# A change to a kernel

A Trainium2 kernel in raw Bass for eight cores. Each change is traced through the code before it is run; then its result is given, and at the end why.

## The inputs

From the reference program:

~~~python
D_MODEL = 1024
BATCH = 1
SEQ = 1024
DEPTH = 2
CHUNK = 64
HEAD_DIM = 64
A_HEADS = 8
A_LEFT_CHUNKS = 8
A_MAX_REL = 256
B_Q_HEADS = 8
B_KV_HEADS = 2
B_GROUP = B_Q_HEADS // B_KV_HEADS
B_WINDOW = 128
B_LEFT_CHUNKS = B_WINDOW // CHUNK - 1
ROPE_THETA = 10000.0
RMS_EPS = 1e-6
WIDTH_A = A_HEADS * HEAD_DIM
WIDTH_B = B_Q_HEADS * HEAD_DIM
KV_WIDTH_B = B_KV_HEADS * HEAD_DIM
SPLITS = (WIDTH_A, WIDTH_A, WIDTH_A, WIDTH_A, WIDTH_B, KV_WIDTH_B, KV_WIDTH_B, WIDTH_B, D_MODEL, D_MODEL)
D_IN = sum(SPLITS)
kernel_name = "hybrid_chunked_relbias_swa_sink_gated_merge"
_drawn_inputs = setup_inputs
def setup_inputs(seed: int = 0) -> dict:
    key = jax.random.key(seed)
    ks = jax.random.split(key, 10)
    x = jax.random.normal(ks[0], (BATCH, SEQ, D_MODEL), jnp.float32)
    offsets = jax.random.randint(ks[1], (BATCH,), 0, 100000, dtype=jnp.int32)
    positions = offsets[:, None] + jnp.arange(SEQ, dtype=jnp.int32)[None, :]
    norm_g = 1.0 + 0.05 * jax.random.normal(ks[2], (DEPTH, D_MODEL), jnp.float32)
    w_in = jax.random.normal(ks[3], (DEPTH, D_MODEL, D_IN), jnp.float32) * D_MODEL ** -0.5
    rel_bias = 0.5 * jax.random.normal(ks[4], (DEPTH, A_HEADS, 2 * A_MAX_REL + 1), jnp.float32)
    sinks = 0.5 * jax.random.normal(ks[5], (DEPTH, B_Q_HEADS), jnp.float32)
    w_a_out = jax.random.normal(ks[6], (DEPTH, WIDTH_A, D_MODEL), jnp.float32) * WIDTH_A ** -0.5
    w_b_out = jax.random.normal(ks[7], (DEPTH, WIDTH_B, D_MODEL), jnp.float32) * WIDTH_B ** -0.5
    w_out = jax.random.normal(ks[8], (DEPTH, D_MODEL, D_MODEL), jnp.float32) * D_MODEL ** -0.5
    final_g = 1.0 + 0.05 * jax.random.normal(ks[9], (D_MODEL,), jnp.float32)
    return {"x": x, "positions": positions, "norm_g": norm_g, "w_in": w_in,
            "rel_bias": rel_bias, "sinks": sinks, "w_a_out": w_a_out,
            "w_b_out": w_b_out, "w_out": w_out, "final_g": final_g}
def setup_inputs(seed=0):
    import zlib
    import numpy as np
    out = dict(_drawn_inputs(seed))
    spreads = {}
    factors = {'norm_g': 6.359, 'sinks': 8.0}
    for name, (base, spread) in spreads.items():
        noise = np.random.default_rng([zlib.crc32(name.encode()), seed]).standard_normal(out[name].shape)
        drawn = base * np.exp(spread * noise) if base else spread * noise
        out[name] = __import__('jax').numpy.asarray(drawn.astype(out[name].dtype))
    for name, factor in factors.items():
        out[name] = (out[name] * factor).astype(out[name].dtype)
    return out
~~~

## The kernel

This version passes the check below. Parts that the changes do not touch are left out, as marked.

~~~python
from collections import namedtuple
from contextlib import ExitStack
import concourse.bass as bass
import numpy as np
from concourse import mybir
F32 = mybir.dt.float32
F32R = mybir.dt.float32r
I32 = mybir.dt.int32
ACT = mybir.ActivationFunctionType
ALU = mybir.AluOpType
CORES = 8
P = 128
# ... lines 13 to 16 left out
HD = 64
# ... lines 18 to 20 left out
WIDTH = HEADS * HD
KV_HEADS = 2
KVW = KV_HEADS * HD
HALF = HD // 2
ROPE_THETA = 10000.0
EPS = 1e-6
SCALE = HD ** -0.5
# ... lines 28 to 38 left out
NA = 3
# ... lines 40 to 42 left out
ROOTS = [(0, [3], 1), (0, [4], 2), (0, [5], 3), (0, [6, 7], 5), (0, [0, 1, 2], 8),
# ... lines 44 to 53 left out
def plan_units():
    units = []
    for l in range(DEPTH):
        i = 0
        for which in "AB":
            for p in range(HP):
                for u in (range(2) if which == "A" else [None]):
                    for m in QT[l]:
                        keys = list(range(max(0, m - LEFT[which]), m + 1))
                        units.append(Unit(len(units), i, l, which, p, u, m, keys))
                        i += 1
    return units
UNITS = plan_units()
OF_LAYER = [[t for t in UNITS if t.l == l] for l in range(DEPTH)]
# ... lines 68 to 90 left out
    if n < 18:
        return n % 4
    if n < NW:
        return (2, 3, 4, 5, 0, 1)[(n - 18) % 6]
    if n < OUT1:
        return (n - NW) % SLOTS
    return SLOTS + n - OUT1 if n < OUT1 + 4 else n - OUT1 - 2
FORMER, held = {}, {}
for n in range(2 * NW):
    FORMER[n] = held.get(slot(n))
    held[slot(n)] = n
Piece = namedtuple("Piece", "n l kind a b blocks tiles")
PIECES, PN = [], {}
def add_piece(l, kind, a, b, blocks, tiles):
    PN[l, kind, a, b] = len(PIECES)
    PIECES.append(Piece(len(PIECES), l, kind, a, b, [W[(l, *x)] for x in blocks], tiles))
    return len(PIECES) - 1
def v_pieces(l, half, tiles):
    return [add_piece(l, "V", half, t, [("vA", 2 * half), ("vA", 2 * half + 1)], [t]) for t in tiles]
def k_pieces(l, p, parts=None):
    return [add_piece(l, "K", p, i, [("kA", p)], [None]) for i in parts or range(3 if l == 0 else 2)]
def q_pieces(p):
    return [add_piece(0, "Q", p, i, [("qA", p)], [None]) for i in range(2)]
def kv_pieces(l):
    return [add_piece(l, "KV", 0, a, [("kB", 0), ("vB", 0)], [a, a + 1]) for a in KBT[l][::2]]
def qb_pieces(l, half):
    tiles = ([3, 4], [5, 6], [7]) if l == 0 else ([7],)
    return [add_piece(l, "QB", half, i, [("qB", 2 * half), ("qB", 2 * half + 1)], ts) for i, ts in enumerate(tiles)]
def z_pieces(l):
    if l == 0:
        return [add_piece(0, "Z", b, i, [("zA", b) if b < 4 else ("zB", b - 4)], [None]) for b in range(8) for i in range(2)]
    return [add_piece(1, "Z2", f, 0, [("zA", 2 * f), ("zA", 2 * f + 1)] if f < 2 else
                      [("zB", 2 * f - 4), ("zB", 2 * f - 3)], [7]) for f in range(4)]
FILL = [{}, {}]
def spread(l, pieces, first, last):
    chunks = [(n, c) for n in pieces for c in range(KC * len(PIECES[n].tiles))]
    steps = last - first + 1
    for s in range(steps):
        some = chunks[len(chunks) * s // steps:len(chunks) * (s + 1) // steps]
        for n in sorted({n for n, _ in some}):
            of = [c for m, c in some if m == n]
            FILL[l].setdefault(first + s, []).append((n, of[0], of[-1] + 1))
# ... lines 133 to 143 stand in the diff
V_FIRST[1] = [n for t in HT[1] for half in range(2) for n in v_pieces(1, half, [t])]
QA = [add_piece(1, "QA", half, 0, [("qA", 2 * half), ("qA", 2 * half + 1)], [7]) for half in range(2)]
spread(1, QA, -2, -2)
spread(1, k_pieces(1, 0), -1, -1)
spread(1, k_pieces(1, 1), 0, 0)
spread(1, kv_pieces(1), 1, 1)
spread(1, qb_pieces(1, 0), 2, 2)
spread(1, k_pieces(1, 2), 2, 2)
spread(1, k_pieces(1, 3), 3, 3)
spread(1, qb_pieces(1, 1), 4, 4)
Z2 = z_pieces(1)
G2 = [add_piece(1, "G2", br, c, [("gAgB"[2 * br:2 * br + 2], 2 * c), ("gAgB"[2 * br:2 * br + 2], 2 * c + 1)], [7])
      for br in range(2) for c in range(4)]
for i, n in enumerate(Z2 + G2):
    spread(1, [n], 5 + i, 5 + i)
STAGED = ("KV", "QB", "QA", "Z2")
STEP0 = (-2, -2)
LAG_T, LAG_V, LAG_Y = 2, 3, 4
STEPS = [len(OF_LAYER[0]) + LAG_Y, len(OF_LAYER[1]) + LAG_Y + 2]
ENDS = {}
for l in range(DEPTH):
    for s, some in FILL[l].items():
        for n, _, c in some:
            if c == KC * len(PIECES[n].tiles):
                ENDS[n] = s
OUT_AT, latest = {}, [-99, -99]
for x in PIECES:
    if x.n in ENDS:
        latest[x.l] = OUT_AT[x.n] = max(latest[x.l], ENDS[x.n] + (x.kind in STAGED))
def rank(kinds):
    no, out = 0, {}
    for x in PIECES:
        if x.kind in kinds:
            no += 1
            out[x.n] = no
    return out
OUT_NO = rank(("V", "K", "Q", "KV", "QB", "QA", "Z"))
STAGE_NO, ROPE_NO = rank(STAGED), rank(("KV", "QB"))
KV_NO, G2_NO, Z2_NO = rank(("KV",)), rank(("G2",)), rank(("Z2",))
def staged_at(l, s):
    return [x.n for x in PIECES if x.l == l and x.kind in STAGED and ENDS.get(x.n) == s]
def out_at(l, s):
# ... lines 186 to 216 left out
for n in range(LOADS1, OUT1):
    LOAD_AT[1].setdefault(max(release_step(n), -1), []).append(n)
LOAD_AT[1][12] += range(OUT1, OUT1 + 4)
BIAS_BUFS = 3
BRANCH_ORDER = ((0, 0), (1, 0), (0, 1), (1, 1), (2, 0), (2, 1), (3, 0), (3, 1))
O_UNITS = ([(c, t) for c in range(4) for t in ([3, 4, 5], [6, 7])], [(c, [7]) for c in range(4)])
def last_unit(l, b):
    which, p = "AB"[b // HP], b % HP
    return [t for t in OF_LAYER[l] if t.which == which and t.p == p][-1].i
GATE_AT = [{}, {}]
for l in range(DEPTH):
    for b in range(2 * HP):
        z = OUT_AT[PN[0, "Z", b, 1]] if l == 0 else OUT_AT[PN[1, "Z2", b // 2, 0]]
        GATE_AT[l].setdefault(max(z + 1, last_unit(l, b) + LAG_Y), []).append(b)
def build(nc, x, positions, norm_g, weights, rel_bias, sinks, final_g, rope_freq, pad, out):
    ctx = ExitStack()
    with ctx:
        base = (nc.sbuf_base + 1023) // 1024 * 1024 - 512
        def at(name, shape, dt, kb):
            return nc.alloc_sbuf_tensor_at(name, shape, dt, offset=base + int(kb * 1024))
        def sem(name):
            return ctx.enter_context(nc.semaphore(name))
        def wait(eng, s, value):
            if value > 0:
                eng.wait_ge(s, value)
        hTb = [at(f"hTb{i}", [P, KC, NB], F32R, 20 * i) for i in range(2)]
        hTa = [at(f"hTa{i}", [P, KC, NA * P], F32R, 40 + 12 * i) for i in range(2)]
        h_f = [at(f"h_f{i}", [P, KC, NB], F32, 20 * i) for i in range(2)]
        w_hi = at("w_hi", [P, SLOTS, KC, P], F32R, 64)
        w_lo = at("w_lo", [P, SLOTS, KC, P], F32R, 112)
        w_raw = at("w_raw", [P, SLOTS, KC, P], F32, 112)
        wx_hi = at("wx_hi", [P, 4, KC, P], F32R, 40)
        wx_lo = at("wx_lo", [P, 4, KC, P], F32R, 156)
        wx_raw = at("wx_raw", [P, 4, KC, P], F32, 156)
        xt = at("xt", [P, ST, D], F32, 156)
        xr = at("xr", [P, NB // P, D], F32, 136)
        xs7 = at("xs7", [P, D], F32, 108)
        junk = [at("junk0", [P, 2, D], F32, 128), at("junk1", [P, 2, 256], F32, 60), at("junk2", [P, 2, 256], F32, 102)]
        table = at("table", [DEPTH * HEADS, TW], F32, 136)
        ext = at("ext", [DEPTH * HEADS, EXT], F32, 141)
        norm_row = [at("norm_row0", [P, D], F32, 96), at("norm_row1", [P, D], F32, 182)]
        k_st = [[[at(f"k0{q}{u}", [P, SEQ], F32R, (128, 160)[q] + 4 * u) for u in range(2)] for q in range(2)],
                [[at(f"k1{q}{u}", [P, NB], F32R, 40 + 5 * q + 2.5 * u) for u in range(2)] for q in range(HP)]]
# ... lines 260 to 266 stand in the diff
        vb_st = [at("vb0", [P, 6, KV_HEADS, 3, HD], F32R, 52), at("vb1", [P, 2, KV_HEADS, 3, HD], F32R, 183.5)]
        pt = [at(f"pt{i}", [P, 5, 2, P], F32R, 102 + 5 * i) for i in range(2)]
        ptb = [at(f"ptb{i}", [P, 2, 2, 2, P], F32R, 102 + 5 * i) for i in range(2)]
# ... lines 270 to 277 stand in the diff
        yg = [[at("yg_hi", [P, KC, NB], F32R, 136), at("yg_lo", [P, KC, NB], F32R, 156)],
              [hTb[0][:, :, 2 * P:3 * P], hTb[1][:, :, 0:P]]]
        mg = [[at("mg0_hi", [P, KC, NB], F32R, 40), at("mg0_lo", [P, KC, NB], F32R, 88)],
              [at("mg1_hi", [P, KC, P], F32R, 144), at("mg1_lo", [P, KC, P], F32R, 148)]]
        gate = [at(f"gate{i}", [P, NB], F32, 188 + 2.5 * i) for i in range(2)]
        merged = [at("merged0", [P, NB], F32, 193), at("merged1", [P, NB], F32, 60)]
        y1, z_row, merged_row = [h_f[0][:, :, i * P:i * P + P] for i in (0, 1, 3)]
        gate_row = [h_f[1][:, :, i * P:i * P + P] for i in (1, 2)]
        g_row = at("g_row", [P, D], F32, 60)
        y_fin = at("y_fin", [P, D], F32, 188)
        corner = at("corner", [P, 2, CHUNK], F32, 195.5)
        pad_bc = at("pad_bc", [P, SEQ], F32R, 196)
        pad_f = at("pad_f", [P, SEQ], F32, 196)
        mask_b = at("mask_b", [P, 6, P], F32, 200)
        cos_t = at("cos_t", [P, ST, HALF], F32, 203)
        sin_t = at("sin_t", [P, ST, HALF], F32, 204)
        ident = at("ident", [P, P], F32, 205)
        ones = at("ones", [P, P], F32R, 205.5)
        small = at("small", [P, 320], F32, 206)
        nsink = small[:, 16:32]
        part_sq = small[:, 32:128].rearrange("p (l m c) -> p l m c", l=3, c=4)
        ssq, rms, rstd, rsq = [small[:, 128 + 24 * i:152 + 24 * i].rearrange("p (l m) -> p l m", l=3)
                               for i in range(4)]
        nmax, esum, rinv = [small[:, 224 + 16 * i:240 + 16 * i].rearrange("p (i u) -> p i u", u=2) for i in range(3)]
        warm = small[:, 272:274]
        pos_i = at("pos_i", [P, ST], I32, 207.25)
        pos_f = at("pos_f", [P, ST], F32, 207.28125)
        freq = at("freq", [P, HALF], F32, 207.3125)
        ang = at("ang", [P, 2, ST * HALF], F32, 96)
        turns = at("turns", [P, ST * HALF], F32, 98)
        turns_i = at("turns_i", [P, ST * HALF], I32, 99)
        wrap = at("wrap", [P, ST * HALF], F32, 100)
        acc = ctx.enter_context(nc.psum_tensor("acc", [P, 8, 512], F32))
        ext_dram = nc.dram_tensor("ext_dram", [DEPTH * HEADS, EXT + 1], F32, kind="Internal").ap()
        bias_dram = nc.dram_tensor("bias_dram", [DEPTH * HEADS, P, SW], F32, kind="Internal").ap()
        def flat(i):
            return acc[:, 2 * i:2 * i + 2, :].rearrange("p b c -> p (b c)")
        x_in = [sem(f"x_in{m}") for m in range(ST)]
        x_res = [sem(f"x_res{m}") for m in range(ST)]
        w_in = [sem(f"w_in{i}") for i in range(SLOTS + 4)]
        bias_in = [sem(f"bias_in{i}") for i in range(BIAS_BUFS)]
        bias_out = [sem(f"bias_out{i}") for i in range(3)]
        (table_in, rope_in, sinks_in, norm_in, pad_in, gain_in, out_s, ext_ready, ext_out, ident_s, tab, tab_act, no_sq,
# ... lines 321 to 361 left out
            if kind in ("gA", "gB"):
                return g_done, 2 * b + (kind == "gB") + 1
            if kind == "ab":
                return yo_done, 2 * b + 2 if l == 0 else 2 * KC + BRANCH_ORDER.index((b // 2, 1)) + 1
            return o_done, max(f for f, u in enumerate(O_UNITS[0]) if u[0] == b // 2) + 1
        def x_tile(l, t):
            return xt[:, (t - NA) % ST, :] if l == 0 else xr[:, t - NA, :]
        def h_rows(t):
            if t < NA:
                return [h[:, :, t * P:t * P + P] for h in hTa]
            return [h[:, :, (t - NA) * P:(t - NA + 1) * P] for h in hTb]
        def h_cols(half):
            return [h[:, :, 320 * half:320 * half + 320] for h in hTb]
        def halves(ap):
            return ap.rearrange("p (n c) -> p n c", n=2)
        def bank(n):
            return acc[:, 5 + n % 3, :]
        def turned(n):
            return bank(n).rearrange("p (b s) -> p b s", b=2)
        def rows_of(u):
            return slice(u * HD, u * HD + HD)
        def s_of(t):
            return s_buf[t.l][t.i % len(s_buf[t.l])]
        def s_pair(t):
            return s_of(t)[:, 0:528].rearrange("p (u c) -> p u c", u=2)
        def scores_psum(t):
            if t.which == "A":
                return flat(0)[:, P:P + len(t.keys) * P]
            return acc[:, t.i % 2, :].rearrange("p (u c) -> p u c", u=2)
        def head(t):
            return t.l * HEADS + 2 * t.p + t.u
        def tr_bank(g):
            return acc[:, 2 + g % 2, :]
        def y_place(t, u):
            cols = slice((t.m - QT[t.l][0]) * P, (t.m - QT[t.l][0] + 1) * P)
            if t.l == 1:
                return y1[rows_of(u), t.p + (HP if t.which == "B" else 0), :]
            return (ya if t.which == "A" else yb)[rows_of(u), t.p, cols]
        def y_block(l, b):
            if l == 1:
                return y1[:, b, :]
            return ya[:, b, :] if b < HP else yb[:, b - HP, :]
# ... lines 404 to 410 stand in the diff
            if x.l == 1:
                return slice(320 * x.b, 320 * x.b + 320)
            return slice(0, NA * P) if x.b == 0 else slice(NA * P + 320 * (x.b - 1), NA * P + 320 * x.b)
        def k_moving(x):
            return [h[:, :, :] for h in hTa] if x.l == 0 and x.b == 0 else h_cols(x.b - (x.l == 0))
        def k_buffer(x):
            return k_st[x.l][x.a % 2 if x.l == 0 else x.a]
        def branch_psum(c, br):
            return acc[:, ((0, 1), (2, 5))[br][c % 2], 0:256]
        def merge_psum(c):
            return acc[:, 3 + c % 2, 0:256]
        def o_psum(l, f):
            return flat(f % 4) if l == 0 else acc[:, (6, 7, 0, 1)[f], :]
        GA, BA, GB, BB = [acc[:, 2 * i:2 * i + 2, 0:320] for i in (0, 1, 3, 2)]
        BIAS_HEADS = DEPTH * HEADS
        A_UNITS = [t for t in UNITS if t.which == "A"]
        def last_of_head(h):
            return [t for t in A_UNITS if head(t) == h][-1]
        def first_of_head(h):
            return [t for t in A_UNITS if head(t) == h][0]
        def last_of_pair(l, which, p):
            return [t for t in UNITS if (t.l, t.which, t.p) == (l, which, p)][-1]
        block = ctx.enter_context(nc.Block())
        @block.sync
        def _(sp):
            x_v = x.rearrange("(m p) c -> p m c", p=P)
            def load(n):
                if FORMER[n] is not None:
                    sp.wait_ge(*used(FORMER[n]))
                elif n >= OUT1:
                    sp.wait_ge(av_done, OF_LAYER[1][FIRST_B[1]].g)
                elif n >= NW:
                    sp.wait_ge(o_done, len(O_UNITS[0]))
                    sp.wait_ge(ht_ps, HT0[1] + 2)
                elif n >= 18:
                    sp.wait_ge(av_done, OF_LAYER[0][FIRST_B[0]].g)
                raw, _, _ = w_parts(n)
                sp.dma_start(raw, weights[n // NW, block_id(n)]).then_inc(w_in[slot(n)], 16)
            def load_x(l, t):
                sp.dma_start(x_tile(l, t), x_v[:, t, :]).then_inc((x_in, x_res)[l][t], 16)
            def load_bias(h):
                sp.wait_ge(bias_out[0 if h < BIAS_BUFS else 1 if h < HEADS else 2], 16)
# ... lines 453 to 513 left out
            for half in range(2):
                sp.wait_ge(fin_y, half + 1)
                cols = slice(half * D // 2, (half + 1) * D // 2)
# ... lines 517 to 519 left out
        def _(pool):
# ... lines 521 to 591 left out
            def steps(l):
                units = OF_LAYER[l]
                for s in range(STEP0[l], STEPS[l]):
                    for t in units[FIRST_B[l]:]:
# ... lines 596 to 600 left out
                    if 0 <= s < len(units):
                        probs(units[s])
# ... lines 603 to 619 left out
        def _(pe):
# ... lines 621 to 647 left out
            def piece(n, first, end):
# ... lines 649 to 653 left out
                for c in range(first, end):
                    j, k = divmod(c, KC)
                    if x.tiles[0] is None:
# ... lines 657 to 659 left out
                    else:
                        t = x.tiles[j]
# ... lines 662 to 665 left out
                if end == KC * len(x.tiles):
                    mm.then_inc(pj_done, 1)
            def turn(n):
                x = PIECES[n]
                pe.wait_ge(rope_o, STAGE_NO[n])
                wide = P if x.kind == "KV" else 2 * P
                for cb in range(wide // P):
                    for j in range(len(x.tiles)):
                        mm = pe.transpose(turned(n)[:, cb, j * P:j * P + P],
                                          rc[x.l][:, j * wide + cb * P:j * wide + cb * P + P], ident[:, :])
                mm.then_inc(rt_ps, 1)
            def qk(t):
# ... lines 678 to 682 left out
                if t.which == "A":
# ... lines 684 to 687 left out
                    if t.l == 0:
                        q = q_st[0][t.p % 2][t.u][:, :, (t.m - NA) * P:(t.m - NA + 1) * P]
# ... lines 690 to 703 left out
                if t.m == QT[t.l][0] and t.p % 2 == 0:
                    half = t.p // 2
                    last = PN[t.l, "QB", half, 2 if t.l == 0 else 0]
                    pe.wait_ge(pj_out, max(OUT_NO[last], OUT_NO[PN[t.l, "KV", 0, 6]]))
                wait(pe, mx_done, t.g if t.i == FIRST_B[t.l] else t.g - 1)
                kv, k0 = t.p // 2, (t.keys[0] - KBT[t.l][0]) * P
                rows = slice((t.m - QT[t.l][0]) * P, (t.m - QT[t.l][0] + 1) * P)
                for u in range(2):
                    q = qb_st[t.l][t.p // 2][:, 2 * (t.p % 2) + u, rows]
                    for part in range(2):
                        mm = pe.matmul(scores_psum(t)[:, u, :], q, kb_st[t.l][:, kv, part, k0:k0 + 2 * P],
                                       start=part == 0, stop=part == 1)
                mm.then_inc(qk_done, 1)
            def tr(t):
                pe.wait_ge(pr_done, t.g + 1)
                for i, (first, k) in enumerate(parts_of(t)):
                    g = GROUP0[t.g] + i
                    wait(pe, pl_done, g - 1)
                    if t.which == "A":
                        for j in range(k):
                            a = (first + j) * P
                            mm = pe.transpose(tr_bank(g)[:, j * P:j * P + P], s_of(t)[:, a:a + P], ident[:, :])
                    else:
                        for j in range(2):
                            for u in range(2):
                                mm = pe.transpose(tr_bank(g)[:, (2 * j + u) * P:(2 * j + u + 1) * P],
                                                  s_pair(t)[:, u, j * P:j * P + P], ident[:, :])
                    mm.then_inc(tr_done, 1)
            def av(t):
                pe.wait_ge(pl_done, GROUP0[t.g + 1])
                wait(pe, y_done, t.g)
                if t.which == "A":
                    pe.wait_ge(pj_out, max(OUT_NO[v_piece(t, m)] for m in t.keys))
                    for j, m in enumerate(t.keys):
                        v = v_tile(t.l, t.p // 2, m)[:, t.p % 2, 2 * t.u:2 * t.u + 2, :].rearrange("p i c -> p (i c)")
                        mm = pe.matmul(acc[:, 4, 0:256], v, pt[t.g % 2][:, j, :, :], start=j == 0,
                                       stop=j == len(t.keys) - 1)
                else:
                    for u in range(2):
                        for j, m in enumerate(t.keys):
                            v = vb_st[t.l][:, m - KBT[t.l][0], t.p // 2, 1 - u:3 - u, :].rearrange("p i c -> p (i c)")
                            mm = pe.matmul(acc[:, 4, 256 * u:256 * u + 256], v, ptb[t.g % 2][:, j, :, u, :],
                                           start=j == 0, stop=j == 1)
                mm.then_inc(av_done, 1)
            def steps(l):
                units = OF_LAYER[l]
# ... lines 750 to 759 stand in the diff
                        av(units[s - LAG_V])
            def gates_and_branches():
                pe.wait_ge(mx_done, END[0])
                pe.wait_ge(pl_done, GROUP0[END[0]])
                pe.wait_ge(pj_out, max(v for n, v in OUT_NO.items() if PIECES[n].l == 0))
                for i in range(KC):
                    for br, name in enumerate(("gA", "gB")):
                        n = W[0, name, i]
                        pe.wait_ge(*split_done(n))
                        wait(pe, sig_done, 2 * (i - 1) + br + 1)
                        for h in range(2):
                            mov = h_cols(h)
                            for k in range(KC):
                                mm = mm3((GA, GB)[br][:, h, :], w_one(n, k), [v[:, k, :] for v in mov], k == 0, k == KC - 1)
                        mm.then_inc(g_done, 1)
                    n = W[0, "ab", i]
                    pe.wait_ge(*split_done(n))
                    if i == 0:
                        pe.wait_ge(y_done, END[0])
                        pe.wait_ge(yg_l, 2 * HP)
                    for br in range(2):
                        wait(pe, mm_done, 3 * (i - 1) + br + 1)
                        for h in range(2):
                            for k in range(4):
                                mov = [v[:, 4 * br + k, 320 * h:320 * h + 320] for v in yg[0]]
                                mm = mm3((BA, BB)[br][:, h, :], w_one(n, 4 * br + k), mov, k == 0, k == 3)
                        mm.then_inc(yo_done, 1)
            def out_products():
                for f, (c, tiles) in enumerate(O_UNITS[0]):
                    n = W[0, "out", 2 * c]
                    pe.wait_ge(*split_done(n))
                    pe.wait_ge(*split_done(n + 1))
                    if f < 4:
                        pe.wait_ge(*((sig_done, 2 * 7 + 1) if f == 0 else (mm_done, 3 * 7 + (1 if f == 1 else 2))))
                    else:
                        pe.wait_ge(x_new, f - 3)
                    for j, t in enumerate(tiles):
                        rows = slice((t - NA) * P, (t - NA + 1) * P)
                        for k in range(KC):
                            if f == 0 and j == 0:
                                pe.wait_ge(mg_l, k + 1)
                            mm = mm3(o_psum(0, f)[:, 256 * j:256 * j + 256], [v[:, k, rows] for v in mg[0]], w_pair(n, k),
# ... lines 802 to 817 left out
            for i in range(len(HT[1])):
                for half in range(2):
                    piece(V_FIRST[1][2 * i + half], 0, KC)
# ... lines 821 to 848 left out
                pe.wait_ge(*split_done(n + 1))
                pe.wait_ge(yg_l, 2 * HP + 4 * br + 4)
                if c >= 2:
                    pe.wait_ge(mm_done, 3 * (KC + c - 2) + br + 1)
                for k in range(4):
                    mm = mm3(branch_psum(c, br), [v[:, 4 * br + k, :] for v in yg[1]], w_pair(n, 4 * br + k), k == 0, k == 3)
                mm.then_inc(yo_done, 1)
                if br == 1 and c >= 2:
                    merge_transposes(c - 2)
            merge_transposes(2)
            out_row(0, range(4))
            merge_transposes(3)
            out_row(0, range(4, KC)).then_inc(o_done, 1)
            for f in range(1, 4):
                out_row(f, range(KC)).then_inc(o_done, 1)
        @block.scalar
        def _(act):
            copy = ACT.Copy
            n_squares = [0]
            def squares(l, t, c0, cols, part):
                wait(act, sq_done, n_squares[0] - 1)
                n_squares[0] += 1
                act.activation(junk[l][:, n_squares[0] % 2, 0:cols], x_tile(min(l, 1), t)[:, c0:c0 + cols], ACT.Square,
                               accum_out=part_sq[:, l, t, part:part + 1]).then_inc(sq_done, 1)
            def root(i):
                l, tiles, _ = ROOTS[i]
                at_ = slice(tiles[0], tiles[-1] + 1)
                act.wait_ge(ms_done, i + 1)
                act.activation(rms[:, l, at_], ssq[:, l, at_], ACT.Sqrt).then_inc(rt_done, 1)
            def split_hi(n):
                if hi_engine(n) == "act":
                    raw, hi, _ = w_parts(n)
                    act.wait_ge(*landed(n))
                    act.activation(hi, raw, copy).then_inc(hi_act, 1)
            def h_hi(l, i):
                t, no = HT[l][i], HT0[l] + i
                act.wait_ge(ht_ps, no + 1)
                act.activation(h_rows(t)[0], flat(i % 2).rearrange("p (k s) -> p k s", k=KC), copy).then_inc(ht_hi, 1)
            def evac_hi(n):
                x, ps = PIECES[n], bank(n)
                if x.kind in STAGED:
                    act.wait_ge(rt_ps, STAGE_NO[n])
# ... lines 891 to 897 stand in the diff
                    src = ps[:, 0:256].rearrange("p (j u c) -> p j u c", j=2, u=2)
                    ins = act.activation(v_tile(x.l, x.a, x.tiles[0])[:, :, 0:4:3, :], src, copy)
                elif x.kind == "K":
                    if x.l == 0 and x.a >= 2:
                        act.wait_ge(qk_done, last_of_pair(0, "A", x.a - 2).g + 1)
                    cols = k_cols(x)
                    for u in range(2):
                        ins = act.activation(k_buffer(x)[u][rows_of(u), cols], ps[rows_of(u), 0:cols.stop - cols.start], copy)
                elif x.kind == "Q":
                    if x.a == 0:
                        act.wait_ge(ext_out, 16)
                    cols = slice(320 * x.b, 320 * x.b + 320)
                    for u in range(2):
                        q = q_st[0][x.a % 2][u]
                        act.activation(q[rows_of(u), 0, cols], ps[rows_of(u), 0:320], copy)
                        ins = act.activation(q[rows_of(1 - u), 1, cols], ps[rows_of(u), 0:320], copy)
                elif x.kind == "KV":
                    w = len(x.tiles) * P
                    cols = slice((x.tiles[0] - KBT[x.l][0]) * P, (x.tiles[0] - KBT[x.l][0]) * P + w)
                    for u in range(2):
                        src = ps[rows_of(u), 0:w]
                        act.activation(kb_st[x.l][rows_of(u), u, u, cols], src, copy)
                        ins = act.activation(kb_st[x.l][rows_of(1 - u), u, 1 - u, cols], src, copy)
                elif x.kind == "QB":
                    if x.l == 0:
                        act.wait_ge(qk_done, last_of_pair(0, "A", 2 + x.a).g + 1)
                    w = len(x.tiles) * P
                    c0 = (x.tiles[0] - QT[x.l][0]) * P
                    for u in range(2):
                        ins = act.activation(qb_st[x.l][x.a][rows_of(u), u:4:2, c0:c0 + w], turned(n)[rows_of(u), :, 0:w], copy)
                elif x.kind == "QA":
                    for u in range(2):
                        h, src = slice(4 * x.a + u, 4 * x.a + 4, 2), turned(n)[rows_of(u), :, 0:P]
                        act.activation(q1_st[rows_of(u), h, 0, :], src, copy)
                        ins = act.activation(q1_st[rows_of(1 - u), h, 1, :], src, copy)
                else:
                    b, half = x.a, x.b
                    if b < 2:
                        act.wait_ge(qk_done, OF_LAYER[0][FIRST_B[0]].g)
                    else:
                        act.wait_ge(zy_done, b - 1)
                    ins = act.activation(z_act[b % 2][:, 320 * half:320 * half + 320], ps[:, 0:320], ACT.Tanh, scale=0.5)
# ... lines 940 to 949 left out
            def staged_hi(n):
                x = PIECES[n]
                if x.kind == "KV":
                    act.wait_ge(rope_m, 2 * ROPE_NO[n])
                    t0 = x.tiles[0] - KBT[x.l][0]
                    src = bank(n).rearrange("p (m i c) -> p m i c", m=2, c=HD)[:, :, 2:4, :]
                    act.activation(vb_st[x.l][:, t0:t0 + 2, :, 1, :], src, copy).then_inc(vb_hi, 1)
                elif x.kind == "Z2":
                    act.wait_ge(pj_done, n + 1)
                    act.wait_ge(rt_ps, STAGE_NO[n] - 1)
                    act.activation(rc[1][:, :], bank(n)[:, 0:256], ACT.Tanh, scale=0.5).then_inc(z2_tanh, 1)
# ... lines 961 to 991 left out
            def steps(l):
                units = OF_LAYER[l]
                for s in range(STEP0[l], STEPS[l]):
                    if 0 <= s < len(units):
                        exps(units[s])
                    for n in out_at(l, s):
                        {"Z2": z2_out_of, "G2": g2_out_of}.get(PIECES[n].kind, evac_hi)(n)
                    for n in staged_at(l, s):
                        staged_hi(n)
                    if 0 <= s - LAG_T < len(units):
                        p_hi(units[s - LAG_T])
                    if 0 <= s - LAG_V < len(units):
                        y_out(units[s - LAG_V])
# ... lines 1005 to 1046 left out
            for f, (c, tiles) in enumerate(O_UNITS[0]):
                act.wait_ge(x_new, f + 1)
                for t in tiles:
# ... lines 1050 to 1087 left out
        def _(dve):
# ... lines 1089 to 1127 left out
            def inverse_root(i):
                l, tiles, sq = ROOTS[i]
                at_ = slice(tiles[0], tiles[-1] + 1)
# ... lines 1131 to 1159 left out
            def evac_lo(n):
                x, ps = PIECES[n], bank(n)
                dve.wait_ge(pj_hi, OUT_NO[n])
                if x.kind == "V":
                    v = v_tile(x.l, x.a, x.tiles[0])
# ... lines 1165 to 1179 left out
                elif x.kind == "KV":
                    w = len(x.tiles) * P
                    cols = slice((x.tiles[0] - KBT[x.l][0]) * P, (x.tiles[0] - KBT[x.l][0]) * P + w)
# ... lines 1183 to 1186 left out
                elif x.kind == "QB":
                    w = len(x.tiles) * P
                    c0 = (x.tiles[0] - QT[x.l][0]) * P
# ... lines 1190 to 1203 left out
            def rope(n):
                x = PIECES[n]
                nt, wide, t0 = len(x.tiles), 4 if x.kind == "KV" else 8, x.tiles[0]
# ... lines 1207 to 1209 left out
                both = [v[x.l][:, 0:nt * wide * HALF] for v in (rc, rs)]
# ... lines 1211 to 1214 left out
                if x.kind == "KV":
                    dve.wait_ge(vb_hi, KV_NO[n])
                    v = vb_st[x.l][:, t0 - KBT[x.l][0]:t0 - KBT[x.l][0] + 2]
                    src = bank(n).rearrange("p (m i c) -> p m i c", m=2, c=HD)[:, :, 2:4, :]
# ... lines 1219 to 1224 left out
            def staged(n):
# ... lines 1226 to 1228 left out
                elif x.kind == "QA":
                    dve.wait_ge(pj_done, n + 1)
                    dve.wait_ge(rt_ps, STAGE_NO[n] - 1)
                    dve.tensor_copy(rc[1][:, :], bank(n)[:, 0:256]).then_inc(rope_o, 1)
                else:
                    dve.wait_ge(z2_tanh, Z2_NO[n])
                    dve.scalar_tensor_tensor(out=rc[1][:, :], in0=rc[1][:, :], scalar=1.0, in1=bank(n)[:, 0:256],
                                             op0=ALU.add, op1=ALU.mult).then_inc(rope_o, 1)
            def maxes(t):
# ... lines 1238 to 1248 left out
                mi = t.m - NA
# ... lines 1250 to 1254 left out
                                                   ALU.add, ALU.min, nmax[:, i, u:u + 1])
                ins.then_inc(mx_done, 1)
            def recips(t):
                i = t.g % 8
                heads = slice(0, 1 if t.which == "A" else 2)
                dve.wait_ge(ex_done, t.g + 1)
                dve.reciprocal(rinv[:, i, heads], esum[:, i, heads]).then_inc(ri_done, 1)
            def p_lo(t):
                for i, (first, k) in enumerate(parts_of(t)):
                    g = GROUP0[t.g] + i
                    dve.wait_ge(ph_done, g + 1)
                    if t.which == "A":
                        hi, lo = [pt[t.g % 2][:, first:first + k, part, :] for part in range(2)]
                        src = tr_bank(g)[:, 0:k * P].rearrange("p (n c) -> p n c", c=P)
                    else:
                        hi, lo = [ptb[t.g % 2][:, :, part, :, :] for part in range(2)]
                        src = tr_bank(g).rearrange("p (j u c) -> p j u c", j=2, u=2)
                    dve.tensor_tensor(lo, src, hi.bitcast(F32), ALU.subtract).then_inc(pl_done, 1)
            def y_add(t, part):
                if part == 0:
                    dve.wait_ge(y_half, t.g + 1)
                else:
                    dve.wait_ge(y_mid, t.g + 1)
                for u in [t.u] if t.which == "A" else range(2):
                    c0 = (0 if t.which == "A" else 256 * u) + P * part
                    y = y_place(t, u)
                    ins = dve.tensor_tensor(y, acc[rows_of(u), 4, c0:c0 + P], y, ALU.add)
                ins.then_inc((y_mid, y_done)[part], 1)
            def gating(l, b):
                which, p = "AB"[b // HP], b % HP
                if l == 0:
                    dve.wait_ge(pj_out, OUT_NO[PN[0, "Z", b, 1]])
                else:
                    dve.wait_ge(z2_out, b // 2 + 1)
                dve.wait_ge(y_done, last_of_pair(l, which, p).g + 1)
                y = y_block(l, b)
                dve.tensor_tensor(y, y, z_act[b % 2][:, :] if l == 0 else z_row[:, b, :], ALU.mult).then_inc(zy_done, 1)
            def gated_lo(l, b):
                hi, lo = [v[:, b, :] for v in yg[l]]
                dve.wait_ge(yg_h, 2 * HP * l + b + 1)
                dve.scalar_tensor_tensor(out=lo, in0=y_block(l, b), scalar=0.5 if l == 0 else 1.0, in1=hi.bitcast(F32),
                                         op0=ALU.mult, op1=ALU.subtract).then_inc(yg_l, 1)
# ... lines 1297 to 1311 stand in the diff
                    for n in staged_at(l, s):
                        staged(n)
                    if 0 <= s - LAG_T < len(units):
                        p_lo(units[s - LAG_T])
                    for b in GATE_AT[l].get(s, ()):
                        gating(l, b)
                    if l == 0 and 0 <= s < TAB_STEPS:
                        wait(dve, tab, s)
                        angle_step(s)
                    for n in SPLIT_AT[l].get(s, ()):
                        split_lo(n)
                    if l == 1:
                        for b in GATE_AT[1].get(s - 2, ()):
                            gated_lo(1, b)
            inverse_root(0)
            dve.wait_ge(norm_in, 16)
            over_rms(0, 0)
            split_lo(1)
            h_lo(0, 0)
            for i in (1, 2):
                inverse_root(i)
                over_rms(0, i)
            bias_rows()
            h_lo(0, 1)
            evac_lo(V_FIRST[0][0])
            inverse_root(3)
            over_rms(0, 3)
            for i in range(2, len(HT[0])):
                h_lo(0, i)
                if i == 3:
                    inverse_root(4)
                evac_lo(V_FIRST[0][i - 1])
                if i + 2 < len(HT[0]):
                    over_rms(0, i + 2)
            evac_lo(V_FIRST[0][-1])
            dve.wait_ge(sinks_in, 16)
            dve.tensor_scalar(nsink, nsink, -1.0, None, ALU.mult)
            steps(0)
            dve.wait_ge(zy_done, 2 * HP)
            for b in range(2 * HP):
                gated_lo(0, b)
            for i in range(KC):
# ... lines 1354 to 1366 left out
            def residual(f):
                c, tiles = O_UNITS[0][f]
                if f < 2:
                    for t in tiles:
                        dve.wait_ge(x_res[t], 16)
                dve.wait_ge(o_done, f + 1)
                a = tiles[0] - NA
                xv = xr[:, a:a + len(tiles), 256 * c:256 * c + 256]
                dve.tensor_tensor(xv, o_psum(0, f)[:, 0:256 * len(tiles)].rearrange("p (m c) -> p m c", c=256), xv,
# ... lines 1376 to 1388 left out
            for i in range(len(HT[1])):
                if i == 1:
                    over_rms(1, 4)
                for half in range(2):
                    evac_lo(V_FIRST[1][2 * i + half])
                    if (i, half) in ((2, 1), (3, 1)):
                        split_lo(NW + 2 * i + half)
# ... lines 1396 to 1434 left out
            for half in range(2):
                cols = slice(half * D // 2, (half + 1) * D // 2)
# ... lines 1437 to 1467 left out
~~~

## The check

Each version is built for the chip and then run in the instruction-level simulator with its race detector on. The run must end, and the outputs must be finite and agree with the reference within bounds. A version can fail by a data race, a semaphore race, a deadlock, NaN or inf, wrong values, a read of memory that it has not written, or a refusal by the build. The simulator fills memory that was never written with NaN and refuses most reads of bytes that still belong to an earlier tile.

## Change 1, to the kernel above

~~~diff
--- before.py
+++ after.py
@@ -133,11 +133,11 @@
 V_FIRST = [v_pieces(0, 0, HT[0]), None]
 spread(0, k_pieces(0, 0), -2, -2)
 spread(0, q_pieces(0), -1, -1)
-spread(0, k_pieces(0, 1) + q_pieces(1), 0, 9)
-spread(0, k_pieces(0, 2) + q_pieces(2), 10, 19)
-spread(0, v_pieces(0, 1, [0, 1, 2]), 20, 22)
-spread(0, v_pieces(0, 1, [3, 4]), 23, 23)
-spread(0, v_pieces(0, 1, [5, 6]) + k_pieces(0, 3, [0]) + v_pieces(0, 1, [7]) + k_pieces(0, 3, [1, 2]) + q_pieces(3), 24, 29)
+spread(0, k_pieces(0, 1) + q_pieces(1), 0, 8)
+spread(0, k_pieces(0, 2) + q_pieces(2), 10, 18)
+spread(0, v_pieces(0, 1, [0, 1, 2, 3]), 20, 22)
+spread(0, v_pieces(0, 1, [4, 5]) + k_pieces(0, 3, [0]) + v_pieces(0, 1, [6]) + k_pieces(0, 3, [1]) + v_pieces(0, 1, [7]) +
+       k_pieces(0, 3, [2]) + q_pieces(3), 23, 28)
 spread(0, kv_pieces(0) + qb_pieces(0, 0), 30, 37)
 spread(0, qb_pieces(0, 1), 40, 44)
 spread(0, z_pieces(0), 45, 61)
@@ -260,7 +260,7 @@
         q_st = [[[at(f"q0{q}{u}", [P, 2, NB], F32R, (136, 168)[q] + 5 * u) for u in range(2)] for q in range(2)]]
         q1_st = at("q1_st", [P, HEADS, 2, P], F32R, 144)
         v_st = [at("v_st0", [P, ST, 2, 4, HD], F32R, 80), at("v_st1", [P, NB // P, HP, 4, HD], F32R, 156)]
-        v_late = at("v_late", [P, NA, 2, 4, HD], F32R, 96)
+        v_late = [at(f"v_late{i}", [P, 2, 4, HD], F32R, (96, 98, 100, 156)[i]) for i in range(NA + 1)]
         qb_st = [[at(f"qb0{i}", [P, 4, NB], F32R, (136, 160)[i]) for i in range(2)],
                  [at(f"qb1{i}", [P, 4, P], F32R, 60 + 2 * i) for i in range(2)]]
         kb_st = [at("kb0", [P, KV_HEADS, 2, 6 * P], F32R, 40), at("kb1", [P, KV_HEADS, 2, 2 * P], F32R, 96)]
@@ -270,8 +270,8 @@
         s_buf = [[at(f"s0{i}", [P, SW], F32, 146 + 2.5 * i) for i in range(4)],
                  [at(f"s1{i}", [P, SW], F32, 176 + 2.5 * i) for i in range(3)]]
         bias = [at(f"bias{i}", [P, SW], F32, 188 + 2.5 * i) for i in range(BIAS_BUFS)]
-        rc = [at("rc0", [P, 512], F32, 156), at("rc1", [P, 256], F32, 100)]
-        rs = [at("rs0", [P, 512], F32, 158), at("rs1", [P, 256], F32, 186.5)]
+        rc = [at("rc0", [P, 512], F32, 80), at("rc1", [P, 256], F32, 100)]
+        rs = [at("rs0", [P, 512], F32, 82), at("rs1", [P, 256], F32, 186.5)]
         ya = at("ya", [P, HP, NB], F32, 178)
         yb = at("yb", [P, HP, NB], F32, 88)
         z_act = [at(f"z_act{i}", [P, NB], F32, 170 + 2.5 * i) for i in range(2)]
@@ -404,7 +404,7 @@
         def v_tile(l, half, t):
             if l == 1:
                 return v_st[1][:, t - NA, 2 * half:2 * half + 2]
-            return v_late[:, t] if half == 1 and t < NA else v_st[0][:, t]
+            return v_late[t] if half == 1 and t <= NA else v_st[0][:, t]
         def v_piece(t, m):
             return PN[t.l, "V", t.p // 2, m]
         def k_cols(x):
@@ -750,10 +750,14 @@
                 for s in range(STEP0[l], STEPS[l]):
                     if 0 <= s < len(units):
                         qk(units[s])
-                    for n in staged_at(l, s - 1):
-                        turn(n)
+                    if l == 1:
+                        for n in staged_at(l, s - 1):
+                            turn(n)
                     for n, first, end in FILL[l].get(s, ()):
                         piece(n, first, end)
+                    if l == 0:
+                        for n in staged_at(l, s - 1):
+                            turn(n)
                     if 0 <= s - LAG_T < len(units):
                         tr(units[s - LAG_T])
                     if 0 <= s - LAG_V < len(units):
@@ -891,7 +895,7 @@
                 else:
                     act.wait_ge(pj_done, n + 1)
                 if x.kind == "V":
-                    if x.l == 0 and x.a == 1 and x.tiles[0] < NA:
+                    if x.l == 0 and x.a == 1 and x.tiles[0] <= NA:
                         act.wait_ge(tab_act, 2)
                     elif x.l == 0 and x.a == 1:
                         act.wait_ge(av_done, last_of_pair(0, "A", 1).g + 1)
@@ -1297,15 +1301,12 @@
             def steps(l):
                 units = OF_LAYER[l]
                 for s in range(STEP0[l], STEPS[l]):
+                    if 0 <= s - LAG_Y < len(units):
+                        y_add(units[s - LAG_Y], 0)
+                        y_add(units[s - LAG_Y], 1)
                     if 0 <= s < len(units):
                         maxes(units[s])
-                    old = 0 <= s - LAG_Y < len(units)
-                    if old:
-                        y_add(units[s - LAG_Y], 0)
-                    if 0 <= s < len(units):
                         recips(units[s])
-                    if old:
-                        y_add(units[s - LAG_Y], 1)
                     for n in out_at(l, s):
                         if n in OUT_NO:
                             evac_lo(n)
~~~

### Trace

1. The hunks, in order.
 - Layer 0 FILL: K1/Q1 take steps 0-8, K2/Q2 take 10-18, late V 0-3 takes 20-22, and a mixed run takes 23-28. Piece numbers, banks `5 + n % 3` and ranks shift.
 - `v_late` becomes four tensors at 96, 98, 100 and 156 KiB.
 - `rc0`/`rs0` move from 156/158 to 80/82.
 - `v_tile` sends half 1, t <= 3 to `v_late`.
 - PE `steps`: in layer 0, `turn` now follows `piece`.
 - ACT `evac_hi`: late tile 3 now waits `tab_act` 2 instead of `av_done`.
 - DVE `steps`: both `y_add` parts come before `maxes`, and `recips` follows `maxes`.

2. Unit numbering in layer 0. The queries are tiles 3 to 7, so an A pair has 2 x 5 = 10 units: pair 1 is 10-19, pair 2 is 20-29, pair 3 is 30-39. B starts at 40 and ends at 59. `av` of unit i runs at PE step i + 3.

3. Are the V tiles ready for pair 2? V0-3 make 32 chunks over three steps: 10, 11, 11. V3 ends at step 22 and `out_at(0, 22)` drains it. Unit 20 (keys 0-3) has its `av` at step 23, so it is ready. The next run has 16 + 8 + 8 + 8 + 8 + 8 + 16 = 72 chunks, 12 per step. V4 ends at 23, V5 at 24, K3.0 at 24, V6 at 25, V7 and K3.1 at 26, K3.2 at 27, Q3 at 28. Units 21, 22, 23 and 24 need V4, V5, V6 and V7 at steps 24, 25, 26 and 27. Each is drained one step before. `pe.wait_ge(pj_out, max(OUT_NO[...]))` covers the data in any case.

4. Can a drain wait on something PE issues only later? V4 waits `av_done` >= 20. Unit 19's `av` is at PE step 22, before V4's matmuls at 23. K2 waits `qk_done` >= 10, given at step 9, while K2 starts at 10. K3 waits `qk_done` >= 20, given at step 19. Q2 and Q3 have no wait of their own for the old queries, but follow K2 and K3 on ACT, whose waits cover those reads. Pair 1's K and Q end at step 8, before unit 10. No cycle appears.

5. The `v_late` bytes. One tile is 2 x 4 x 64 x 4 = 2048 B, so 96-102 is as before and tile 3 fills 156-158. `s0` buffers end at 156 and `k01` starts at 160. `xt` slot 0 (tile 3 of x) covers 156-160, but its transposes precede `h_hi` on ACT, which waits `ht_ps` long before step 22. `yg_lo` at 156 is written after `steps(0)`, and `v_st1` and `wx` belong to layer 1. The last read of tile 3 is by pair 3, before step 43.

6. Late tile 3 lost its `av_done` wait. Did that wait protect something? It protected `v_st0[:, 3]`, which half 0 still reads; that tile is no longer overwritten by half 1. `v_tile` uses `t <= NA` and the ACT condition uses `<= NA`, so they agree. Tiles 4-7 keep the `av_done` wait. Indexing the bare tensor with `[:, :, 0:4:3, :]` or `[:, t.p % 2, ...]` gives the same view shape; the exact DVE low-part line is left out.

7. `rc0`/`rs0` at 80-84 lie on `v_st0` tiles 0 and 1. Half 1 uses `v_late` for those, so the last reader is unit 19's `av` at PE step 22. The first rope is for KV piece 0, whose 16 chunks at 11 per step end at step 31. The DVE must see that piece's `pj_done`. TensorE matmuls complete in program order (the Trainium skill, "TensorE: Matmul & The Clock Gate"), so the reads are over.

8. Is anything else at 80-84? `w_hi` starts at 64 with 4 KiB per slot, so slot 4 is 80-84. Slots 4 and 5 (`w_lo` 128-136) appear first for n = 20 and 21, through `(2, 3, 4, 5, 0, 1)[(n - 18) % 6]`. The load of n = 20 waits `av_done` = 40, reached at PE step 42, and writes only the raw slot at 128. The split into `w_hi` comes later. QB half 1 has 40 chunks over 40-44, ending at steps 41, 43 and 44. Its last rope is on DVE at step 44 and its last `turn` on PE at step 45. The hazard is therefore a split of n = 20 before the turn at 45.

9. When must n = 20 be split? Blocks 0-17 are the q, k, v, kB, vB and qB blocks, so n = 18 would be zA 0 and n = 20 zA 2, pieces 4 and 5 of Z. Z has 128 chunks over 17 steps; chunk 32 falls in step 49. A split on ACT after its step 45 is ordered by `act.wait_ge(rt_ps, STAGE_NO[n])` of the last QB drain. On Pool, after step 47's exchange with DVE, it is ordered through `pj_hi`. `SPLIT_AT` and `hi_engine` are left out, so the split step is not shown. Need at 49 leaves room, but this is the open risk.

10. `turn` after `piece`: can the fill need a bank that only the delayed turn frees? KV and QB half 0 end at steps 31, 32, 34, 35, 37 and 37. Piece 3 of that run starts at 34 and needs piece 0, turned at 32. Piece 4 starts at 35 and needs piece 1, turned at 33. Piece 5 starts at 37 and needs piece 2, turned at 35. At 45, seven Z chunks touch only the next piece. With two endings at 37, the second rope can wait for `rt_ps` of the first, turned at 38 where no fill exists; `maxes(37)` is already issued. No cycle.

11. The DVE order. `y_add(s - 4)` waits `y_half` from ACT step s - 1, which needs `av(s - 4)` at PE step s - 1. That needs `pl_done` from DVE step s - 2 and `y_done` from `y_add(s - 5)` at DVE step s - 1. None needs `maxes(s)`. Part 1 still waits `y_mid` >= t.g + 1, so the same-engine read-after-write stays guarded. `recips(s)` waits `ex_done` from `exps(s)`, which follows `maxes(s)`.

12. Weighing. Readiness, banks, `v_late` and DVE order all close. The riskiest new access is `rc0`/`rs0` at 80-84 beneath `w_hi` slot 4; `rt_ps` on ACT closes it if the split comes after step 45, and the need at step 49 makes that likely. The forecast is a pass, with a data race there as the main alternative.

Verdict before the run: it passes the check (chance of passing: 70 in 100).

### Result

The version passed the check. It also gave the right result on a Trainium2 chip.

## Why change 1 passed

A near version read memory that it had not written, or went out of bounds:

~~~text
RuntimeError: Attempt to read data for sbuf tensor hTa1_52 (id: 9) accessed memory that's potentially conflicting with
  - v_late3_93 (line 236, 
~~~

From that version to this one:

~~~diff
--- before.py
+++ after.py
@@ -261,5 +261,5 @@
         q1_st = at("q1_st", [P, HEADS, 2, P], F32R, 144)
         v_st = [at("v_st0", [P, ST, 2, 4, HD], F32R, 80), at("v_st1", [P, NB // P, HP, 4, HD], F32R, 156)]
-        v_late = [at(f"v_late{i}", [P, 2, 4, HD], F32R, (96, 98, 100, 61)[i]) for i in range(NA + 1)]
+        v_late = [at(f"v_late{i}", [P, 2, 4, HD], F32R, (96, 98, 100, 156)[i]) for i in range(NA + 1)]
         qb_st = [[at(f"qb0{i}", [P, 4, NB], F32R, (136, 160)[i]) for i in range(2)],
                  [at(f"qb1{i}", [P, 4, P], F32R, 60 + 2 * i) for i in range(2)]]
@@ -271,6 +271,6 @@
                  [at(f"s1{i}", [P, SW], F32, 176 + 2.5 * i) for i in range(3)]]
         bias = [at(f"bias{i}", [P, SW], F32, 188 + 2.5 * i) for i in range(BIAS_BUFS)]
-        rc = [at("rc0", [P, 512], F32, 156), at("rc1", [P, 256], F32, 100)]
-        rs = [at("rs0", [P, 512], F32, 158), at("rs1", [P, 256], F32, 186.5)]
+        rc = [at("rc0", [P, 512], F32, 80), at("rc1", [P, 256], F32, 100)]
+        rs = [at("rs0", [P, 512], F32, 82), at("rs1", [P, 256], F32, 186.5)]
         ya = at("ya", [P, HP, NB], F32, 178)
         yb = at("yb", [P, HP, NB], F32, 88)
~~~

The easiest place to break is the home of late tile 3. It is 2 KiB, written by ACT and DVE (high and low parts) at step 22 and read by pairs 2 and 3 up to PE step 42.

At 61 KiB, as in the near version, it lies inside `hTa1`, which covers 52 to 64. `k_moving` still reads all of `hTa` for the piece from `k_pieces(0, 3, [0])`, whose chunks run at step 24. That is likely the read in the message, which names `hTa1` and `v_late3` but no instruction.

At 156 it lies after `s_buf` (ends at 156) and before `k01` (160). The old `rc0` and `rs0` covered 156 to 160, and the first rope follows the KV piece that ends at step 31, while pair 3 still reads tile 3. So they move to 80 and 82, onto tiles 0 and 1 of `v_st0`. `v_late[t] if half == 1 and t <= NA` sends the later half elsewhere, and the old half's last read of tile 1 is unit 17, at PE step 20. The first wait of `rope` is in a part left out, but printed waits order it: the DVE's `evac_lo` of late V tile 4, at step 23, waits `pj_hi` for that piece, and ACT drains that piece only after `av_done` >= 20, so every read by pairs 0 and 1 is over.

The rule, from the code's offsets: bytes may be reused only after their last reader. `v_late3` at 156 with `rc0` still there: not run.

The trace in hindsight. The forecast was right. Steps 5 and 7 decided it, by placing `v_late3` at 156 and the rope buffers at 80 to 84.

Step 7 has a false statement: "the last reader is unit 19's `av` at PE step 22". `A_LEFT_CHUNKS = 8` is four tiles, and `pt` holds five keys. Tile 0 is last read by unit 16 and tile 1 by unit 17, at PE steps 19 and 20. The margin is larger than stated. Its `pj_done` wait for the rope stands in lines left out; the `av_done` wait of V4, passed on through `pj_hi`, is the printed guard.

Step 5 never asks what the old `rc0` at 156 would do to tile 3.

Steps 8 and 9 leave `w_hi` slot 4 open; block numbering, `SPLIT_AT` and `hi_engine` are left out, so the ordering there was a guess. The simulator found no race in its run; the correct chip result shows no harm in that run. No second fault was named.

To carry over. When a buffer is moved onto bytes with another owner, list every later reader of the old owner, including pieces that the same change reschedules, and every buffer that already borrows the new place.
